# A change to a kernel

A Trainium2 kernel in raw Bass. Each change is traced through the code before it is run; then its result is given, and at the end why.

## The inputs

From the reference program:

~~~python
D_MODEL = 1024
BATCH = 1
SEQ = 1024
DEPTH = 2
N_A_LAYERS = DEPTH // 2
N_B_LAYERS = DEPTH - N_A_LAYERS
CONV_WIDTH = 31
N_HEADS = 8
HEAD_DIM = D_MODEL // N_HEADS // 2
V_DIM = 2 * HEAD_DIM
QK_WIDTH = N_HEADS * 2 * HEAD_DIM
V_WIDTH = N_HEADS * V_DIM
D_FF = -(-(8 * D_MODEL) // (3 * 256)) * 256
Q_BLOCK = 128
EPS = 1e-6
kernel_name = "yoco_conformer_diffattn_alibi"
_drawn_inputs = setup_inputs
def setup_inputs(seed: int = 0) -> dict:
    key = jax.random.key(seed)
    ks = iter(jax.random.split(key, 32))
    f32 = jnp.float32
    def nrm(shape, scale):
        return jax.random.normal(next(ks), shape, f32) * scale
    def gain(shape):
        return 1.0 + nrm(shape, 0.02)
    D = D_MODEL
    return {
        "x": nrm((BATCH, SEQ, D), 1.0),
        "conv_norm_g": gain((N_A_LAYERS, D)),
        "pw1_w": nrm((N_A_LAYERS, D, 2 * D), D ** -0.5),
        "pw1_b": nrm((N_A_LAYERS, 2 * D), 0.02),
        "dw_w": nrm((N_A_LAYERS, CONV_WIDTH, D), CONV_WIDTH ** -0.5),
        "dw_b": nrm((N_A_LAYERS, D), 0.02),
        "conv_ln_g": gain((N_A_LAYERS, D)),
        "conv_ln_b": nrm((N_A_LAYERS, D), 0.02),
        "pw2_w": nrm((N_A_LAYERS, D, D), D ** -0.5),
        "pw2_b": nrm((N_A_LAYERS, D), 0.02),
        "kv_norm_g": gain((D,)),
        "w_k": nrm((D, QK_WIDTH), D ** -0.5),
        "w_v": nrm((D, V_WIDTH), D ** -0.5),
        "attn_norm_g": gain((N_B_LAYERS, D)),
        "w_q": nrm((N_B_LAYERS, D, QK_WIDTH), D ** -0.5),
        "lambda_q1": nrm((N_B_LAYERS, HEAD_DIM), 0.1),
        "lambda_k1": nrm((N_B_LAYERS, HEAD_DIM), 0.1),
        "lambda_q2": nrm((N_B_LAYERS, HEAD_DIM), 0.1),
        "lambda_k2": nrm((N_B_LAYERS, HEAD_DIM), 0.1),
        "subln_g": gain((N_B_LAYERS, V_DIM)),
        "w_o": nrm((N_B_LAYERS, V_WIDTH, D), V_WIDTH ** -0.5),
        "ffn_norm_g": gain((DEPTH, D)),
        "ffn_w1": nrm((DEPTH, D, D_FF), D ** -0.5),
        "ffn_w3": nrm((DEPTH, D, D_FF), D ** -0.5),
        "ffn_w2": nrm((DEPTH, D_FF, D), D_FF ** -0.5),
        "final_norm_g": gain((D,)),
    }
def setup_inputs(seed=0):
    import zlib
    import numpy as np
    out = dict(_drawn_inputs(seed))
    spreads = {}
    factors = {'conv_norm_g': 3.462,
     'pw1_b': 2.898,
     'conv_ln_g': 2.968,
     'conv_ln_b': 3.198,
     'kv_norm_g': 4.477,
     'attn_norm_g': 6.401,
     'lambda_k2': 4.003,
     'subln_g': 6.205,
     'ffn_norm_g': 2.88,
     'final_norm_g': 2.812}
    for name, (base, spread) in spreads.items():
        noise = np.random.default_rng([zlib.crc32(name.encode()), seed]).standard_normal(out[name].shape)
        drawn = base * np.exp(spread * noise) if base else spread * noise
        out[name] = __import__('jax').numpy.asarray(drawn.astype(out[name].dtype))
    for name, factor in factors.items():
        out[name] = (out[name] * factor).astype(out[name].dtype)
    return out
~~~

## The kernel

This version passes the check below. Parts that the changes do not touch are left out, as marked.

~~~python
import math
from contextlib import ExitStack
from dataclasses import dataclass
import concourse.bass as bass
from concourse import mybir
F32 = mybir.dt.float32
F32R = mybir.dt.float32r
F16 = mybir.dt.float16
ALU = mybir.AluOpType
ACT = mybir.ActivationFunctionType
AX_X = mybir.AxisListType.X
P = 128
D = 1024
T = 1024
HT = 512
KC = D // P
TB = T // P
F = 2816
FC = F // P
CW = 31
PAD = CW - 1
HEADS = 8
# ... lines 23 to 26 left out
Q_SHIFT = 2.0 ** -9
MASKED = -65504.0
RING = 4
# ... lines 30 to 92 left out
def square(v, k, hf=0):
# ... lines 94 to 100 left out
ATT_SPLIT_AT, ATT_ROOT_AT = 4, 14
UP_END = F0A.blocks() - KC
FILL = [(2, 2, 2, 2), (2, 2, 1, 0), (2, 2, 2, 0), (2, 2, 1, 0), (1, 1, 2, 1), (2, 1, 2, 1), (1, 1, 2, 1), (1, 2, 2, 3)]
# ... lines 104 to 128 stand in the diff
                     ("final_norm_g", KC), ("subln_g", 1)):
    VECS[_name] = (sum(r for _, r in VECS.values()), _rows)
NVEC = sum(r for _, r in VECS.values())
DWR = CW * KC // 2
KB = 1024
X_AT = 0
S_AT = 32 * KB
G_AT = S_AT + 64 * KB
RAW_AT = G_AT + 48 * KB
W_AT = RAW_AT + 8 * KB
RSTD_AT = W_AT + 32 * KB
R_AT = RSTD_AT + 4 * KB
SMALL_AT = R_AT + 18 * KB
UP = PAD + HT
def trunk(nc, a, out):
    with ExitStack() as ctx:
        base = -(-nc.sbuf_base // 64) * 64
        def at(name, shape, dt, offset):
            return nc.alloc_sbuf_tensor_at(name, shape, dt, offset=base + offset)
        def sem(name):
            return ctx.enter_context(nc.semaphore(name))
        xrow = at("xrow", [P, TB, D], F32, X_AT)
        xT = at("xT", [P, TB, KC, P], F32, X_AT)
        Sh = at("Sh", [P, 2, KC, HT], F32R, S_AT)
        Sl = at("Sl", [P, 2, KC, HT], F32R, S_AT + 32 * KB)
# ... lines 154 to 170 left out
        G1h = at("G1h", [P, 2, 6, HT], F32R, G_AT)
        G1l = at("G1l", [P, 2, 6, HT], F32R, G_AT + 24 * KB)
        tmp1 = at("tmp1", [P, 2, 2, HT], F32, R_AT + 8 * KB)
        sq1 = at("sq1", [P, 2, HT], F32, R_AT + 4 * KB)
        ATh = at("ATh", [P, TB, 2 * P], F32R, G_AT)
        ATl = at("ATl", [P, TB, 2 * P], F32R, G_AT + 8 * KB)
        Qh = at("Qh", [P, T], F32R, G_AT + 16 * KB)
        Ql = at("Ql", [P, T], F32R, G_AT + 20 * KB)
        Kh = at("Kh", [P, T], F32R, G_AT + 24 * KB)
        Kl = at("Kl", [P, T], F32R, G_AT + 28 * KB)
        Vh = at("Vh", [P, TB, P], F32R, G_AT + 32 * KB)
        Vl = at("Vl", [P, TB, P], F32R, G_AT + 36 * KB)
        ob = at("ob", [P, HT], F32, G_AT + 40 * KB)
        rb = at("rb", [P, HT], F32, G_AT + 42 * KB)
        raw = [at(f"raw{r}", [P, KC, P], F32, RAW_AT + r * 4 * KB) for r in range(2)]
        Wh = [at(f"Wh{r}", [P, KC, P], F32R, W_AT + r * 8 * KB) for r in range(RING)]
        Wl = [at(f"Wl{r}", [P, KC, P], F32R, W_AT + r * 8 * KB + 4 * KB) for r in range(RING)]
        rstd = at("rstd", [P, 2, HT], F32, RSTD_AT)
        vS = at("vS", [P, T], F32, R_AT)
        bias = at("bias", [P, T], F16, R_AT + 4 * KB)
        sc0 = at("sc0", [P, 2, T], F32, R_AT + 6 * KB)
# ... lines 192 to 198 stand in the diff
        vec = at("vec", [P, NVEC], F32, SMALL_AT + 1024)
        small = at("small", [P, 48], F32, SMALL_AT + 1024 + 416)
        eps = small[:, 0:1]
        neg_lam = small[:, 1:2]
        sub_g = small[:, 2:3]
# ... lines 204 to 211 left out
        ps = nc.alloc_psum_tensor("ps", [P, 8, HT], F32)
# ... lines 213 to 234 left out
        w_hi = sem("w_hi")
# ... lines 236 to 241 left out
        std_ok = sem("std_ok")
# ... lines 243 to 262 left out
        add_ok = sem("add_ok")
        bias_ok = sem("bias_ok")
        pj_mm = sem("pj_mm")
        pj_ev = sem("pj_ev")
        qk_hi = sem("qk_hi")
        qk_lo = sem("qk_lo")
# ... lines 269 to 274 left out
        tr_hi = sem("tr_hi")
        tr_ev = sem("tr_ev")
        pv_mm = sem("pv_mm")
        osq_ok = sem("osq_ok")
        ov_mm = sem("ov_mm")
        ostd_ok = sem("ostd_ok")
# ... lines 281 to 287 stand in the diff
        wo_ev = sem("wo_ev")
        y_ok = sem("y_ok")
# ... lines 290 to 293 left out
        def flat(ap):
            return ap.rearrange("p a b -> p (a b)")
        Q_R, K_R, V_R = range(3)
        SLOT = {Q_R: 0, K_R: 1, V_R: 3}
# ... lines 298 to 308 stand in the diff
        def down_size(b):
            for f in (F0A, F0B, F1):
# ... lines 311 to 316 left out
        def _(sp):
            for n, (name, (at0, rows)) in enumerate(VECS.items()):
# ... lines 319 to 321 left out
                sp.dma_start(vrow[at0:at0 + rows, :], flat_src).then_inc(vec_in, 16)
            sp.dma_start(dwrow[:, :, :], a["dw_w"][0].rearrange("j (c p) -> (j c) p", p=P)
                         .rearrange("(s q) p -> q s p", s=2)).then_inc(vec_in, 16)
            for n, name in enumerate(("lambda_q1", "lambda_k1", "lambda_q2", "lambda_k2")):
                sp.dma_start(lamv[:, n, :], a[name].broadcast_to([P, HD])).then_inc(vec_in, 16)
            xin = a["x"][0].rearrange("(t p) d -> t p d", p=P)
            for t in range(2):
                sp.dma_start(xrow[:, t, :], xin[t]).then_inc(x_in[t], 16)
            def load(b, src):
                if b >= 2:
                    sp.wait_ge(w_lo, b - 1)
                sp.dma_start(raw[b % 2][:, 0:src.shape[1], :], src).then_inc(raw_in[b % 2], 16)
# ... lines 334 to 337 left out
            for n in range(KC):
                load(gate_block(n), cols(pw1, KC + n))
                load(gate_block(n) + 1, cols(pw1, n))
                if n == 0:
                    for t in range(2, TB):
                        sp.dma_start(xrow[:, t, :], xin[t]).then_inc(x_in[t], 16)
# ... lines 344 to 361 left out
            wv = a["w_v"].rearrange("(k p) n -> p k n", p=P)
            def att_load(h, r):
                if h < HEADS:
                    load(att_block(h, r), (wq, wk, wv)[r][:, :, h * P:(h + 1) * P])
            def store(h, hf):
                sp.wait_ge(o_ev, 2 * h + hf + 1)
                sp.dma_start(o_dram[h, :, hf * HT:(hf + 1) * HT], ob[:, :]).then_inc(o_out, 16)
            wo = a["w_o"][0]
            wo_heads = wo[0:(HEADS - 1) * P, :].rearrange("(k p) n -> p k n", p=P)
            for r in (Q_R, K_R, V_R):
                att_load(0, r)
            att_load(1, Q_R)
            att_load(1, K_R)
            for h in range(HEADS):
                att_load(h + 1, V_R)
                if h == HEADS - 1:
                    for n in range(2):
                        load(WO0 + n, cols(wo_heads, n))
# ... lines 380 to 392 stand in the diff
                else:
                    att_load(h + 2, Q_R)
                    att_load(h + 2, K_R)
                    store(h, 0)
            ffn(F1)
            for t in range(TB):
                sp.wait_ge(yt_ev, t + 1)
                sp.dma_start(out[0, t * P:(t + 1) * P, :], yout[:, t, :]).then_inc(stored, 16)
            sp.wait_ge(stored, 16 * TB)
        @block.gpsimd
        def _(pool):
            pool.memset(ident[:, :], 0.0).then_inc(consts, 1)
            pool.memset(ones[:, :], 1.0).then_inc(consts, 1)
            pool.memset(eps, EPS).then_inc(consts, 1)
# ... lines 407 to 410 left out
            def att_passed(h, r):
# ... lines 412 to 417 left out
                pool.tensor_tensor(raw[b % 2][:, :, :], raw[b % 2][:, :, :], g, ALU.mult).then_inc(raw_ok, 1)
# ... lines 419 to 425 left out
            pool.tensor_scalar(bt, sc1[:, :], Q_SHIFT / QK_SCALE, 0.0, ALU.mult, ALU.add).then_inc(bias_ok, 1)
            def head_bias(h):
# ... lines 428 to 430 left out
                pool.tensor_scalar(bt, bt, 0.5, 0.0, ALU.mult, ALU.add).then_inc(bias_ok, 1)
# ... lines 432 to 446 left out
        def _(act):
# ... lines 448 to 453 left out
            def root(n, hf, i, bank=5):
                act.wait_ge(sum_mm, i + 1)
                act.activation(rstd[:, hf, :], ps[:, bank, :], ACT.Sqrt, bias=eps, scale=1.0 / D).then_inc(std_ok, 1)
            def hi(b):
# ... lines 458 to 463 left out
                else:
                    act.wait_ge(raw_in[b % 2], 16 * (b // 2 + 1))
# ... lines 466 to 472 stand in the diff
                act.wait_ge(x_in[t], 16)
                act.activation(flat(sq[:, :, :]), xrow[:, t, :], ACT.Square,
                               accum_out=xss[:, t:t + 1]).then_inc(xss_ok, 1)
                act.wait_ge(xss_ok, t + 1)
                act.activation(xrs[:, t:t + 1], xss[:, t:t + 1], ACT.Sqrt, bias=eps, scale=1.0 / D).then_inc(xsd_ok, 1)
                if t == 3:
                    hi(0)
                    act.wait_ge(vec_ev, 3)
                    for k in range(KC):
                        act.wait_ge(xn_t, k + 1)
                        act.activation(Sh[:, LA, k, :], ps[:, k, :], ACT.Copy,
                                       scale=col("conv_norm_g", k)).then_inc(s_hi, 1)
                    hi(1)
            for k in range(KC):
                act.wait_ge(xn_t, KC + k + 1)
                act.activation(Sh[:, LB, k, :], ps[:, 4 + k % 4, :], ACT.Copy,
                               scale=col("conv_norm_g", k)).then_inc(s_hi, 1)
            act.wait_ge(lam_s, 2)
            act.activation(lexp, lsum, ACT.Exp).then_inc(lam_e, 1)
            def x_copies(q0):
                for q in range(q0, q0 + 4):
                    act.wait_ge(xr_t, q + 1)
                    act.activation(X(q % KC, q // KC), by_block(ps[:, 4 + q % 4, :]), ACT.Copy).then_inc(xr_ev, 1)
            for n in range(KC):
                for hf in (LA, LB):
# ... lines 498 to 501 left out
                    act.activation(tmp[:, hf, :], ps[:, 2 * hf, :], ACT.Sigmoid,
                                   bias=col("pw1_b", KC + n)).then_inc(sig_ok, 1)
# ... lines 504 to 506 left out
                act.activation(upB[:, n, 0:PAD], upA[:, n, HT:UP], ACT.Copy).then_inc(pad_ok, 1)
            def mean(hf):
                act.wait_ge(mean_mm, KC * (hf + 1))
                act.activation(mu[:, :], ps[:, 4, :], ACT.Copy, scale=1.0 / D).then_inc(mu_ok, 1)
# ... lines 511 to 534 left out
            def ffn(f, beside):
                for i, (g, what, c, b) in enumerate(f.order()):
                    hi(b + 2)
                    beside(i)
                    for j, hf in enumerate(f.halves):
# ... lines 540 to 550 left out
                        elif what == "w3":
# ... lines 552 to 554 left out
                            else:
                                act.activation(G0h[:, c, :], tmp[:, 2 + c % 2, :], ACT.Copy).then_inc(hid_hi, 1)
# ... lines 557 to 568 left out
            for n in range(KC):
                hi(PW2B + n + 2)
                act.wait_ge(x_ok, KC + n + 1)
                act.activation(by_block(Sh[:, LB, n, :]), X(n, LB), ACT.Copy,
                               scale=col("ffn_norm_g", n)).then_inc(s_hi, 1)
                squares(square(SUM_F0B, n), sq, X(n, LB), x_ok, KC + n + 1)
            root(3, LB, square(SUM_F0B, KC - 1))
            def att_high(hf, n, f):
                act.wait_ge(add_ok, f.last_added(n, 0) + 1)
                act.activation(by_block(Sh[:, hf, n, :]), X(n, hf), ACT.Copy).then_inc(s_hi, 1)
            def att_square(hf, n, f):
                squares(square(SUM_ATT_A + hf, n), sq, X(n, hf), add_ok, f.last_added(n, 0) + 1)
# ... lines 581 to 592 left out
                att_square(LB, n, F0B)
            root(5, LB, square(SUM_ATT_B, KC - 1))
            def att_split(h, r):
# ... lines 596 to 602 stand in the diff
            def wo_split(j):
                if j > KC:
                    return
                b = WO0 + j
                act.wait_ge(raw_in[b % 2], 16 * (b // 2 + 1))
                if j == KC:
                    act.wait_ge(pj_mm, 6 * HEADS)
                    act.activation(flat(Wh[3]), flat(raw[b % 2]), ACT.Copy).then_inc(w_hi, 1)
                    return
                act.wait_ge(*((pj_mm, 6 * HEADS) if j < 2 else (wo_mm, 2 * j - 2)))
                act.activation(flat(Wh[j % 2][:, 0:HEADS - 1, :]), flat(raw[b % 2][:, 0:HEADS - 1, :]),
                               ACT.Copy).then_inc(w_hi, 1)
            def split_qk(h, hf):
                cs = slice(hf * HT, (hf + 1) * HT)
                act.wait_ge(pj_ev, 6 * h + (4 if h == 0 or hf else 3))
                if h:
                    act.wait_ge(s_mm, 2 * TB * h)
                act.activation(Qh[:, cs], qS[:, cs], ACT.Copy).then_inc(qk_hi, 1)
                act.activation(Kh[:, cs], kS[:, cs], ACT.Copy).then_inc(qk_hi, 1)
            def exps(t, c):
                w = (t % TB + 1) * P
                act.wait_ge(s_ev, 2 * t + c + 1)
                v = (sc1[:, 0:w] if c else sc0[:, t % 2, 0:w])
                m = 2 * (t % 2) + c
# ... lines 627 to 642 stand in the diff
                if h == HEADS - 1 and hf:
                    act.wait_ge(o_lo, HEADS)
                elif h or hf:
                    act.wait_ge(o_out, 16 * (2 * h + hf))
# ... lines 647 to 659 stand in the diff
            def row(h, i):
                t, last = TB * h + i, h == HEADS - 1
# ... lines 662 to 672 left out
                elif not last:
# ... lines 674 to 676 left out
                if i == 0 and h:
                    out_root(h - 1, 1)
# ... lines 679 to 686 stand in the diff
                        exps(t + 1, 1)
                else:
# ... lines 689 to 695 left out
                        out_last(0)
                    if i:
# ... lines 698 to 703 stand in the diff
            exps(0, 1)
            for h in range(HEADS):
# ... lines 706 to 709 left out
            j0 = LAST_DONE[TB - 1] // 2
            wo_split(j0 + 2)
            out_last(1)
            for j in range(j0 + 1, KC):
# ... lines 714 to 716 left out
            for n in range(KC):
                for hf in F1.halves:
                    act.wait_ge(wo_ev, 4 * KC)
                    act.activation(by_block(Sh[:, hf, n, :]), X(n, hf), ACT.Copy,
                                   scale=col("ffn_norm_g", KC + n)).then_inc(s_hi, 1)
            for n in range(KC):
                for hf in F1.halves:
                    squares(square(SUM_F1, n, hf), sq1, X(n, hf), wo_ev, 4 * KC)
# ... lines 725 to 732 left out
            for t in range(TB):
                act.wait_ge(yt_mm, t + 1)
                act.activation(yout[:, t, :], flat(ps[:, 2 * (t % 4):2 * (t % 4) + 2, :]),
                               ACT.Copy).then_inc(yt_ev, 1)
        @block.vector
        def _(dve):
# ... lines 739 to 785 left out
            def conv(hf, i):
                n, i = i // CONV_OPS, i % CONV_OPS
                up, o = (upB, cvB[:, n, :]) if hf else (upA, cvA[:, n, :])
                before = (KC * hf + n) * CW
# ... lines 790 to 868 left out
            def ffn(f, beside):
# ... lines 870 to 879 left out
                for i, (g, what, c, b) in enumerate(f.order()):
# ... lines 881 to 886 left out
                    for j, hf in enumerate(f.halves):
                        r = f.result(b, j)
                        bank = r % 6 if f.nh == 2 else r % 4
# ... lines 890 to 930 left out
            def operand_low(op, hf, n, gain=None):
                dve.wait_ge(s_hi, op + 1)
                dve.scalar_tensor_tensor(by_block(Sl[:, hf, n, :]), X(n, hf), 1.0 if gain is None else gain,
                                         by_block(Sh[:, hf, n, :].bitcast(F32)), ALU.mult, ALU.subtract).then_inc(s_lo, 1)
# ... lines 935 to 950 left out
            def att_lo(h, r):
                b = att_block(h, r)
                dve.wait_ge(w_hi, b + 1)
                dve.tensor_tensor(flat(Wl[SLOT[r]]), flat(raw[b % 2]), flat(Wh[SLOT[r]]).bitcast(F32),
                                  ALU.subtract).then_inc(w_lo, 1)
            def wo_lo(j):
# ... lines 957 to 961 left out
                dve.tensor_tensor(flat(Wl[s][:, 0:n, :]), flat(raw[b % 2][:, 0:n, :]),
                                  flat(Wh[s][:, 0:n, :]).bitcast(F32), ALU.subtract).then_inc(w_lo, 1)
            def projected(h, m, turn=None):
                cs = slice(m % 2 * HT, (m % 2 + 1) * HT)
                dve.wait_ge(pj_mm, 6 * h + (m if turn is None else turn) + 1)
# ... lines 967 to 976 stand in the diff
                for n, (lo, hi, st) in enumerate(((Ql, Qh, qS), (Kl, Kh, kS))):
                    dve.wait_ge(qk_hi, 4 * h + 2 * hf + n + 1)
                    dve.tensor_tensor(lo[:, cs], st[:, cs], hi[:, cs].bitcast(F32), ALU.subtract).then_inc(qk_lo, 1)
            def score_rows(t, c):
# ... lines 981 to 987 left out
                dve.tensor_tensor_reduce(sc1[:, 0:w] if c else sc0[:, t % 2, 0:w],
                                         flat(ps[:, 2 + 2 * c:4 + 2 * c, :])[:, 0:w], bias[:, b0:b0 + w],
                                         -QK_SCALE / Q_SHIFT, 3e38, ALU.add, ALU.min, negmax[:, m:m + 1]).then_inc(s_ev, 1)
            def att_weights(t):
# ... lines 992 to 997 left out
                dve.tensor_tensor(rlam, rrow[:, 1:2], neg_lam, ALU.mult).then_inc(att_s, 1)
                dve.wait_ge(att_s, 3 * t + 2)
                dve.tensor_scalar(sc1[:, 0:w], sc1[:, 0:w], rlam, None, ALU.mult).then_inc(att_s, 1)
# ... lines 1001 to 1009 stand in the diff
                j0 = 4 * n
                nj = min(4, i + 1 - j0)
# ... lines 1012 to 1018 stand in the diff
                dve.wait_ge(ostd_ok, 2 * h + hf + 1)
                dve.reciprocal(v, v).then_inc(orec_ok, 1)
            def out_norm(h, hf):
                dve.wait_ge(orec_ok, 4 * h + 2 * hf + 2)
# ... lines 1023 to 1030 stand in the diff
                dve.scalar_tensor_tensor(Sl[:, hf, k, :], ob[:, :], sub_g, Sh[:, hf, k, :].bitcast(F32),
                                         ALU.mult, ALU.subtract).then_inc(o_lo, 1)
            def add_out(j):
                hf, n = (j % 2, j // 2) if j < 2 * KC else (j // KC - 2, j % KC)
                dve.wait_ge(wo_mm, j + 1)
                if j >= 2 * KC:
                    dve.wait_ge(wo_ev, 2 * n + hf + 1)
                dve.tensor_tensor(X(n, hf), by_block(ps[:, wo_bank(j), :]), X(n, hf), ALU.add).then_inc(wo_ev, 1)
            def evacuate(h, i, part):
# ... lines 1040 to 1046 stand in the diff
                        add_out(j)
            def row(h, i):
                t, last = TB * h + i, h == HEADS - 1
# ... lines 1050 to 1067 left out
                if i == TB - 1 and not last:
                    qk_low(h + 1, 0)
                evacuate(h, i, 2)
                if i >= 4:
                    weights_low(h, i, 1)
                if i == TB - 1 and not last:
# ... lines 1074 to 1081 stand in the diff
                        score_rows(t + 1, 1)
                else:
                    if i == 0:
# ... lines 1085 to 1091 left out
                    if i:
                        for j in range(LAST_DONE[i - 1], LAST_DONE[i]):
                            if j % 2:
                                wo_lo(j // 2 + 2)
            for turn, m in enumerate(FIRST_ORDER):
                if turn == 2:
                    recip(5, LB)
# ... lines 1099 to 1104 stand in the diff
            dve.wait_ge(bias_ok, 4)
            score_rows(0, 0)
            score_rows(0, 1)
# ... lines 1108 to 1110 left out
            j0 = LAST_DONE[TB - 1]
            for j in range(j0, 2 * KC):
                if j == j0 + 2:
# ... lines 1114 to 1116 left out
                if j == j0 + 3:
# ... lines 1118 to 1133 left out
            for hf in F1.halves:
                recip(8 + hf, hf)
                dve.wait_ge(rstd_ok, 9 + hf)
                for k in range(KC):
                    dve.scalar_tensor_tensor(X(k, hf), X(k, hf), col("final_norm_g", k), by_block(rstd[:, hf, :]),
                                             ALU.mult, ALU.mult).then_inc(y_ok, 1)
        @block.tensor
        def _(pe):
            def transpose(dst, src, m=P):
                return pe.transpose(dst, src, ident[0:m, 0:m])
# ... lines 1144 to 1149 left out
            for t in range(4):
                pe.wait_ge(xn_ok, t + 1)
                for k in range(KC):
                    ins = transpose(ps[:, k, t * P:(t + 1) * P], xn[:, t, k * P:(k + 1) * P])
                    if t == 3:
                        ins.then_inc(xn_t, 1)
            def product(dst, lh, ll, rh, rl, start, stop):
                pe.matmul(dst, ll, rh, start=start, stop=False)
                pe.matmul(dst, lh, rl, start=False, stop=False)
                return pe.matmul(dst, lh, rh, start=False, stop=stop)
            def dense(b, bank, src_h, src_l, chunks, free, value, ready=None):
# ... lines 1161 to 1163 left out
                for k in range(chunks):
                    if ready is not None:
                        ready(k)
                    ins = product(ps[:, bank, :], Wh[s][:, k, :], Wl[s][:, k, :], src_h[:, k, :], src_l[:, k, :],
# ... lines 1168 to 1182 left out
            def x_raw(q0):
                for q in range(q0, q0 + 4):
# ... lines 1185 to 1189 left out
                    for t in range(4):
                        ins = transpose(ps[:, 4 + q % 4, t * P:(t + 1) * P], xrow[:, 4 * hf + t, k * P:(k + 1) * P])
# ... lines 1192 to 1210 left out
            for k in range(KC):
# ... lines 1212 to 1216 left out
                for t in range(4):
                    ins = transpose(ps[:, 4 + k % 4, t * P:(t + 1) * P], xn[:, t, k * P:(k + 1) * P])
# ... lines 1219 to 1250 left out
            def ffn(f, op, first, beside):
                for i, (g, what, c, b) in enumerate(f.order()):
                    for j, hf in enumerate(f.halves):
                        r = f.result(b, j)
                        bank = r % 6 if f.nh == 2 else r % 4
# ... lines 1256 to 1260 left out
                        else:
# ... lines 1262 to 1264 left out
                            dense(b, bank, h, l, f.sizes[g], free, value, ready if c == 0 else None)
# ... lines 1266 to 1274 left out
            for n in range(KC):
                free, value = (add_ok, 3 * KC - 4 + n + 1) if n < 4 else (x_ok, KC + n - 3)
                dense(PW2B + n, n % 4, Sh[:, LA], Sl[:, LA], KC, free, value, s_ready(OP_LN_B * KC) if n == 0 else None)
                if n:
                    add_square(SUM_F0B, n - 1)
            add_square(SUM_F0B, KC - 1)
            def beside_f0b(i):
# ... lines 1282 to 1301 stand in the diff
                h, i = t // TB, t % TB
                qs = slice(i * P, (i + 1) * P)
                if i in (0, 4):
                    pe.wait_ge(qk_lo, 4 * h + 2 + i // 2)
                for c in range(2):
# ... lines 1307 to 1309 left out
                    for n0 in range(0, (i + 1) * P, HT):
                        n1 = min((i + 1) * P, n0 + HT)
# ... lines 1312 to 1339 stand in the diff
                i = 2 * pair + 1
# ... lines 1341 to 1349 stand in the diff
                    c0 = P if j == i else 0
                    ins = product(ps[:, 7, q0 + c0:q0 + 2 * P], Vh[:, j, :], Vl[:, j, :],
# ... lines 1352 to 1366 stand in the diff
            def out_product(u):
                j, k = u // (HEADS - 1), u % (HEADS - 1)
# ... lines 1369 to 1372 left out
                if n == 0:
                    pe.wait_ge(o_lo, k + 1)
                ins = product(ps[:, wo_bank(j), :], Wh[n % 2][:, k, :], Wl[n % 2][:, k, :], Sh[:, hf, k, :],
                              Sl[:, hf, k, :], k == 0, k == HEADS - 2)
                if k == HEADS - 2:
                    ins.then_inc(wo_mm, 1)
            def out_last(j):
# ... lines 1380 to 1382 left out
                pe.wait_ge(o_lo, k + hf + 1)
                out_free(j)
# ... lines 1385 to 1399 stand in the diff
                    scores(t + 1)
                fill(h, i, 0)
# ... lines 1402 to 1419 left out
            for turn, m in enumerate(FIRST_ORDER):
# ... lines 1421 to 1429 left out
            last = (HEADS - 1) * 2 * KC
# ... lines 1431 to 1448 left out
            for t in range(TB):
# ... lines 1450 to 1454 left out
                for k in range(KC):
                    ins = transpose(ps[:, 2 * (t % 4) + k // 4, (k % 4) * P:(k % 4 + 1) * P], xT[:, t, k, :])
# ... lines 1457 to 1475 left out
~~~

## The check

Each version is built for the chip and then run in the instruction-level simulator with its race detector on. The run must end, and the outputs must be finite and agree with the reference within bounds. A version can fail by a data race, a semaphore race, a deadlock, NaN or inf, wrong values, a read of memory that it has not written, or a refusal by the build. The simulator fills memory that was never written with NaN and refuses most reads of bytes that still belong to an earlier tile.

## Change 1, to the kernel above

~~~diff
--- before.py
+++ after.py
@@ -104,25 +104,48 @@
 LAST_FILL = [(2, 2, 2, 2), (0, 0, 0, 0), (0, 0, 2, 1), (0, 2, 1, 0), (3, 3, 3, 2), (3, 2, 3, 2), (2, 2, 3, 2),
              (0, 3, 3, 4)]
 LAST_DONE = [sum(map(sum, LAST_FILL[1:i + 1])) // (HEADS - 1) for i in range(TB)]
-def turns():
+MORDER = (5, 0, 1, 2, 3, 4)
+def projection(h, u):
+    if h == HEADS - 1 and u >= KC:
+        return ("r", (u - KC) // (HEADS - 1)), (u - KC) % (HEADS - 1), HEADS - 1
+    return ("p", h + (u >= KC), MORDER[u // KC]), u % KC, KC
+def row_parts(h, i):
+    table = LAST_FILL if h == HEADS - 1 else FILL
+    u = sum(map(sum, table[:i]))
+    for part in range(4):
+        if part == 1:
+            if i == 5:
+                yield ("o", h, 0), 0, 1
+            yield ("w", h, i, 0), 0, 1
+        if part == 2 and i < 2:
+            yield ("v", h, i), 0, 1
+        if part == 3:
+            if i == 0 and h:
+                yield ("o", h - 1, 1), 0, 1
+            if i >= 4:
+                yield ("w", h, i, 1), 0, 1
+        for n in range(table[i][part]):
+            yield projection(h, u)
+            u += 1
+def through_banks():
+    for m in (0, 2, 1, 3, 4):
+        yield ("p", 0, m), 0, 1
     for h in range(HEADS):
         for i in range(TB):
-            if i == 5:
-                yield "o", h, 0, 0
-            yield "w", h, i, 0
-            if i == 0:
-                yield "v", h, 0, 0
-                if h:
-                    yield "o", h - 1, 1, 0
-            if i == 1:
-                yield "v", h, 1, 0
-            if i >= 4:
-                yield "w", h, i, 1
-    yield "o", HEADS - 1, 1, 0
-TURN = {key: n for n, key in enumerate(turns())}
-TURN_KEYS = list(TURN)
-SPLIT_TURN = {key: n for n, key in enumerate(k for k in TURN if k[0] != "o")}
-TURN_BANKS = (6, 1)
+            yield from row_parts(h, i)
+    yield ("o", HEADS - 1, 1), 0, 1
+def plan():
+    bank, before, idle, holder = {}, {}, [0, 1, 6], {0: None, 1: None, 6: None}
+    for key, step, steps in through_banks():
+        if key not in bank:
+            bank[key] = idle.pop(0)
+            before[key] = holder[bank[key]]
+            holder[bank[key]] = key
+        if step == steps - 1:
+            idle.append(bank[key])
+    return bank, before
+BANK, BEFORE = plan()
+SPLIT_TURN = {key: n for n, key in enumerate(k for k in BANK if k[0] in "wv")}
 VECS = {}
 for _name, _rows in (("conv_norm_g", KC), ("pw1_b", 2 * KC), ("dw_b", KC), ("conv_ln_g", KC), ("conv_ln_b", KC),
                      ("pw2_b", KC), ("ffn_norm_g", 2 * KC), ("kv_norm_g", KC), ("attn_norm_g", KC),
@@ -192,7 +215,7 @@
         sc1 = at("sc1", [P, T], F32, R_AT + 14 * KB)
         qS = at("qS", [P, T], F32, W_AT + 16 * KB)
         kS = at("kS", [P, T], F32, W_AT + 20 * KB)
-        ostage = [qS, kS]
+        oback = at("oback", [P, 2, KC, HT], F32, S_AT + 32 * KB)
         o_dram = nc.dram_tensor("o_dram", (HEADS, P, T), F32, kind="Internal").ap()
         ident = at("ident", [P, P], F32, SMALL_AT)
         ones = at("ones", [P, P], F32, SMALL_AT + 512)
@@ -281,7 +304,7 @@
         orec_ok = sem("orec_ok")
         o_ev = sem("o_ev")
         o_out = sem("o_out")
-        o_in = [sem(f"o_in{r}") for r in range(2)]
+        o_in = [sem(f"o_in{k}") for k in range(HEADS - 1)]
         o_hi = sem("o_hi")
         o_lo = sem("o_lo")
         wo_mm = sem("wo_mm")
@@ -298,11 +321,8 @@
         FIRST_ORDER = (0, 2, 1, 3)
         def att_block(h, r):
             return ATT0 + 3 * h + r
-        def turn_bank(key):
-            return TURN_BANKS[TURN[key] % 2]
         def wo_bank(j):
-            j0 = LAST_DONE[TB - 1]
-            return 0 if j <= j0 else 2 + (j - j0 - 1) % 4
+            return BANK["r", j] if ("r", j) in BANK else 2 + j % 4
         w1, w3, w2 = a["ffn_w1"], a["ffn_w3"], a["ffn_w2"]
         def gate_block(n):
             return PW1 + 2 * n
@@ -380,13 +400,11 @@
                 if h:
                     store(h - 1, 1)
                 if h == HEADS - 1:
+                    sp.wait_ge(pj_mm, 6 * HEADS)
                     for k in range(HEADS - 1):
                         sp.wait_ge(o_out, 32 * (k + 1))
-                        if k < 2:
-                            sp.wait_ge(qk_lo, 4 * HEADS)
-                        else:
-                            sp.wait_ge(o_lo, k - 1)
-                        sp.dma_start(ostage[k % 2][:, :], o_dram[k]).then_inc(o_in[k % 2], 16)
+                        sp.dma_start(oback[:, :, k, :], o_dram[k].rearrange("p (a b) -> p a b", b=HT)) \
+                            .then_inc(o_in[k], 16)
                     for n in range(2, KC):
                         load(WO0 + n, cols(wo_heads, n))
                     load(WO0 + KC, wo[(HEADS - 1) * P:HEADS * P, :].rearrange("p (k n) -> p k n", n=P))
@@ -466,7 +484,7 @@
                 if b >= F1.block0 + RING or RING <= b < F1.block0:
                     act.wait_ge(mm, results_through(b - RING))
                 elif b >= F1.block0:
-                    act.wait_ge(*{0: (wo_mm, 2 * KC - 2), 1: (wo_mm, 2 * KC), 2: (o_lo, HEADS - 1), 3: (wo_mm, 4 * KC)}[s])
+                    act.wait_ge(*{0: (wo_mm, 2 * KC - 2), 1: (wo_mm, 2 * KC), 2: (qk_lo, 4 * HEADS), 3: (wo_mm, 4 * KC)}[s])
                 act.activation(flat(Wh[s][:, 0:n, :]), flat(raw[b % 2][:, 0:n, :]), ACT.Copy).then_inc(w_hi, 1)
             act.wait_ge(consts, 4)
             for t in range(TB):
@@ -596,7 +614,7 @@
                 b = att_block(h, r)
                 act.wait_ge(raw_ok, b - ATT0 + 1)
                 if h:
-                    act.wait_ge(pj_mm, 6 * h - 6 + 2 * r + 2)
+                    act.wait_ge(pj_mm, 3 if (h, r) == (1, Q_R) else 6 * h - 6 + 2 * r + 2)
                 else:
                     act.wait_ge(mm, results_through(ATT0 - 1))
                 act.activation(flat(Wh[SLOT[r]]), flat(raw[b % 2]), ACT.Copy).then_inc(w_hi, 1)
@@ -627,16 +645,16 @@
                 act.activation(v, v, ACT.Exp, bias=negmax[:, m:m + 1], scale=-1.0,
                                accum_out=rowsum[:, m:m + 1]).then_inc(e_ok, 1)
             def v_split(h, n):
-                key = "v", h, n, 0
+                key = "v", h, n
                 act.wait_ge(tr_mm, SPLIT_TURN[key] + 1)
-                act.activation(flat(Vh[:, 4 * n:4 * n + 4, :]), ps[:, turn_bank(key), :], ACT.Copy).then_inc(tr_hi, 1)
+                act.activation(flat(Vh[:, 4 * n:4 * n + 4, :]), ps[:, BANK[key], :], ACT.Copy).then_inc(tr_hi, 1)
             def weights_split(h, i, n):
                 key = "w", h, i, n
                 j0 = 4 * n
                 nj = min(4, i + 1 - j0)
                 act.wait_ge(tr_mm, SPLIT_TURN[key] + 1)
                 act.activation(ATh[:, j0:j0 + nj, (i % 2) * P:(i % 2 + 1) * P],
-                               ps[:, turn_bank(key), 0:nj * P].rearrange("p (j q) -> p j q", q=P),
+                               ps[:, BANK[key], 0:nj * P].rearrange("p (j q) -> p j q", q=P),
                                ACT.Copy).then_inc(tr_hi, 1)
             def out_square(h, hf):
                 act.wait_ge(pv_mm, 4 * h + 2 * hf + 2)
@@ -647,13 +665,11 @@
                 act.activation(ob[:, :], ps[:, 7, :], ACT.Square).then_inc(osq_ok, 1)
             def out_root(h, hf):
                 act.wait_ge(ov_mm, 2 * h + hf + 1)
-                act.activation(rb[:, :], ps[:, turn_bank(("o", h, hf, 0)), :], ACT.Sqrt, bias=eps,
+                act.activation(rb[:, :], ps[:, BANK["o", h, hf], :], ACT.Sqrt, bias=eps,
                                scale=1.0 / P).then_inc(ostd_ok, 1)
             def out_again(k):
-                act.wait_ge(o_in[k % 2], 16 * (k // 2 + 1))
-                act.wait_ge(pj_mm, 6 * HEADS)
-                act.activation(Sh[:, :, k, :], ostage[k % 2].rearrange("p (a b) -> p a b", b=HT), ACT.Copy,
-                               scale=sub_g).then_inc(o_hi, 1)
+                act.wait_ge(o_in[k], 16)
+                act.activation(Sh[:, :, k, :], oback[:, :, k, :], ACT.Copy, scale=sub_g).then_inc(o_hi, 1)
             def out_last(hf):
                 act.wait_ge(o_ev, 2 * HEADS - 1 + hf)
                 act.activation(Sh[:, hf, HEADS - 1, :], ob[:, :], ACT.Copy, scale=sub_g).then_inc(o_hi, 1)
@@ -679,8 +695,10 @@
                 if i >= 4:
                     weights_split(h, i, 1)
                 if not last:
-                    if i in (0, 2, 4):
-                        att_split(h + 1, i // 2)
+                    if i in (0, 2):
+                        att_split(h + 1, K_R + i // 2)
+                    if i == 5 and h < HEADS - 2:
+                        att_split(h + 2, Q_R)
                     if i == TB - 1:
                         split_qk(h + 1, 1)
                         exps(t + 1, 0)
@@ -698,6 +716,7 @@
                         for j in range(LAST_DONE[i - 1] // 2, LAST_DONE[i] // 2):
                             wo_split(j + 2)
             att_split(0, V_R)
+            att_split(1, Q_R)
             split_qk(0, 0)
             split_qk(0, 1)
             exps(0, 0)
@@ -967,10 +986,10 @@
                 if m < 4 and h:
                     dve.wait_ge(qk_lo, 4 * h)
                 if m < 2:
-                    dve.scalar_tensor_tensor(qS[:, cs], ps[:, 0, :], Q_SHIFT, rstd[:, m % 2, :],
+                    dve.scalar_tensor_tensor(qS[:, cs], ps[:, BANK["p", h, m], :], Q_SHIFT, rstd[:, m % 2, :],
                                              ALU.mult, ALU.mult).then_inc(pj_ev, 1)
                 else:
-                    dve.tensor_tensor((kS, vS)[m // 2 - 1][:, cs], ps[:, 0, :], rstd[:, m % 2, :],
+                    dve.tensor_tensor((kS, vS)[m // 2 - 1][:, cs], ps[:, BANK["p", h, m], :], rstd[:, m % 2, :],
                                       ALU.mult).then_inc(pj_ev, 1)
             def qk_low(h, hf):
                 cs = slice(hf * HT, (hf + 1) * HT)
@@ -1001,9 +1020,9 @@
                 dve.wait_ge(att_s, 3 * t + 3)
                 dve.scalar_tensor_tensor(p0, p0, rrow[:, 0:1], sc1[:, 0:w], ALU.mult, ALU.add).then_inc(a_ok, 1)
             def v_low(h, n):
-                key = "v", h, n, 0
+                key = "v", h, n
                 dve.wait_ge(tr_hi, SPLIT_TURN[key] + 1)
-                dve.tensor_tensor(flat(Vl[:, 4 * n:4 * n + 4, :]), ps[:, turn_bank(key), :],
+                dve.tensor_tensor(flat(Vl[:, 4 * n:4 * n + 4, :]), ps[:, BANK[key], :],
                                   flat(Vh[:, 4 * n:4 * n + 4, :]).bitcast(F32), ALU.subtract).then_inc(tr_ev, 1)
             def weights_low(h, i, n):
                 key = "w", h, i, n
@@ -1012,7 +1031,7 @@
                 qs = slice((i % 2) * P, (i % 2 + 1) * P)
                 dve.wait_ge(tr_hi, SPLIT_TURN[key] + 1)
                 dve.tensor_tensor(ATl[:, j0:j0 + nj, qs],
-                                  ps[:, turn_bank(key), 0:nj * P].rearrange("p (j q) -> p j q", q=P),
+                                  ps[:, BANK[key], 0:nj * P].rearrange("p (j q) -> p j q", q=P),
                                   ATh[:, j0:j0 + nj, qs].bitcast(F32), ALU.subtract).then_inc(tr_ev, 1)
             def out_recip(h, hf, part):
                 v = rb[:, part * (HT // 2):(part + 1) * (HT // 2)]
@@ -1023,8 +1042,7 @@
                 dve.tensor_tensor(ob[:, :], ps[:, 7, :], rb[:, :], ALU.mult).then_inc(o_ev, 1)
             def out_again_low(k):
                 dve.wait_ge(o_hi, k + 1)
-                dve.scalar_tensor_tensor(Sl[:, :, k, :], ostage[k % 2].rearrange("p (a b) -> p a b", b=HT), sub_g,
-                                         Sh[:, :, k, :].bitcast(F32), ALU.mult, ALU.subtract).then_inc(o_lo, 1)
+                dve.scalar_tensor_tensor(Sl[:, :, k, :], oback[:, :, k, :], sub_g, Sh[:, :, k, :].bitcast(F32), ALU.mult, ALU.subtract).then_inc(o_lo, 1)
             def out_last_low(hf):
                 k = HEADS - 1
                 dve.wait_ge(o_hi, k + hf + 1)
@@ -1040,7 +1058,7 @@
                 if h < HEADS - 1 or i == 0:
                     u0 = sum(map(sum, FILL[:i])) + sum(FILL[i][:part])
                     for q in range(u0 // KC, (u0 + FILL[i][part]) // KC):
-                        projected(h + (q > 0), (5, 0, 1, 2, 3, 4)[q])
+                        projected(h + (q > 0), MORDER[q])
                 else:
                     u0 = sum(map(sum, LAST_FILL[1:i])) + sum(LAST_FILL[i][:part])
                     for j in range(u0 // (HEADS - 1), (u0 + LAST_FILL[i][part]) // (HEADS - 1)):
@@ -1074,8 +1092,10 @@
                     qk_low(h + 1, 1)
                 evacuate(h, i, 3)
                 if not last:
-                    if i in (0, 2, 4):
-                        att_lo(h + 1, i // 2)
+                    if i in (0, 2):
+                        att_lo(h + 1, K_R + i // 2)
+                    if i == 5 and h < HEADS - 2:
+                        att_lo(h + 2, Q_R)
                     if i == TB - 1:
                         dve.wait_ge(bias_ok, 2 * (h + 1) + 4)
                         score_rows(t + 1, 0)
@@ -1099,6 +1119,7 @@
                     dve.wait_ge(rstd_ok, 6)
                 projected(0, m, turn)
             att_lo(0, V_R)
+            att_lo(1, Q_R)
             projected(0, 4)
             qk_low(0, 0)
             qk_low(0, 1)
@@ -1282,20 +1303,29 @@
                 if ATT_SPLIT_AT < i <= ATT_SPLIT_AT + KC:
                     add_square(SUM_ATT_A, i - ATT_SPLIT_AT - 1)
             ffn(F0B, OP_F0B, lambda r: (x_ok, 2 * KC - 4 + r + 1), beside_f0b)
+            def bank_free(key):
+                b = BEFORE[key]
+                if b is None:
+                    pe.wait_ge(add_ok, 6 * KC)
+                elif b[0] == "p":
+                    pe.wait_ge(pj_ev, 6 * b[1] + (FIRST_ORDER.index(b[2]) if b[1] == 0 and b[2] < 4 else b[2]) + 1)
+                elif b[0] == "o":
+                    pe.wait_ge(ostd_ok, 2 * b[1] + b[2] + 1)
+                elif b[0] == "r":
+                    pe.wait_ge(wo_ev, b[1] + 1)
+                else:
+                    pe.wait_ge(tr_ev, SPLIT_TURN[b] + 1)
             def project(h, m, k0, k1, turn=None):
                 slot, hf = SLOT[m // 2], m % 2
+                key = "p", h, m
                 if k0 == 0:
                     pe.wait_ge(w_lo, att_block(h, m // 2) + 1)
-                    n = 6 * h + (m if turn is None else turn)
-                    if n:
-                        pe.wait_ge(pj_ev, n)
-                    else:
-                        pe.wait_ge(add_ok, 6 * KC)
+                    bank_free(key)
                 for k in range(k0, k1):
                     if turn is not None:
                         pe.wait_ge(s_lo, (OP_ATT + hf) * KC + k + 1)
-                    ins = product(ps[:, 0, :], Wh[slot][:, k, :], Wl[slot][:, k, :], Sh[:, hf, k, :], Sl[:, hf, k, :],
-                                  k == 0, k == KC - 1)
+                    ins = product(ps[:, BANK[key], :], Wh[slot][:, k, :], Wl[slot][:, k, :], Sh[:, hf, k, :],
+                                  Sl[:, hf, k, :], k == 0, k == KC - 1)
                 if k1 == KC:
                     ins.then_inc(pj_mm, 1)
             def scores(t):
@@ -1312,28 +1342,20 @@
                         ins = product(ps[:, 2 + 2 * c + n0 // HT, 0:n1 - n0], Qh[cp, qs], Ql[cp, qs],
                                       Kh[cp, n0:n1], Kl[cp, n0:n1], True, True)
                     ins.then_inc(s_mm, 1)
-            def turn_free(key):
-                n = TURN[key] - 2
-                if n < 0:
-                    pe.wait_ge(std_ok, 6)
-                elif TURN_KEYS[n][0] == "o":
-                    pe.wait_ge(ostd_ok, 2 * TURN_KEYS[n][1] + TURN_KEYS[n][2] + 1)
-                else:
-                    pe.wait_ge(tr_ev, SPLIT_TURN[TURN_KEYS[n]] + 1)
             def v_turn(h, n):
-                key = "v", h, n, 0
+                key = "v", h, n
                 pe.wait_ge(pj_ev, 6 * h + 5 + n)
-                turn_free(key)
+                bank_free(key)
                 for j in range(4):
-                    ins = transpose(ps[:, turn_bank(key), j * P:(j + 1) * P], vS[:, (4 * n + j) * P:(4 * n + j + 1) * P])
+                    ins = transpose(ps[:, BANK[key], j * P:(j + 1) * P], vS[:, (4 * n + j) * P:(4 * n + j + 1) * P])
                 ins.then_inc(tr_mm, 1)
             def weights_turn(h, i, n):
                 key = "w", h, i, n
                 t = TB * h + i
                 pe.wait_ge(a_ok, t + 1)
-                turn_free(key)
+                bank_free(key)
                 for j in range(4 * n, min(4 * n + 4, i + 1)):
-                    ins = transpose(ps[:, turn_bank(key), (j - 4 * n) * P:(j - 4 * n + 1) * P],
+                    ins = transpose(ps[:, BANK[key], (j - 4 * n) * P:(j - 4 * n + 1) * P],
                                     sc0[:, t % 2, j * P:(j + 1) * P])
                 ins.then_inc(tr_mm, 1)
             def values(h, pair):
@@ -1341,9 +1363,9 @@
                 q0 = pair % 2 * 2 * P
                 pe.wait_ge(tr_ev, SPLIT_TURN["w", h, i, i // 4] + 1)
                 if pair == 0:
-                    pe.wait_ge(tr_ev, SPLIT_TURN["v", h, 0, 0] + 1)
+                    pe.wait_ge(tr_ev, SPLIT_TURN["v", h, 0] + 1)
                 if pair == 2:
-                    pe.wait_ge(tr_ev, SPLIT_TURN["v", h, 1, 0] + 1)
+                    pe.wait_ge(tr_ev, SPLIT_TURN["v", h, 1] + 1)
                 if pair % 2 == 0 and 2 * h + pair // 2:
                     pe.wait_ge(o_ev, 2 * h + pair // 2)
                 for j in range(i + 1):
@@ -1352,15 +1374,14 @@
                                   ATh[:, j, c0:2 * P], ATl[:, j, c0:2 * P], j == 0, j == i)
                 ins.then_inc(pv_mm, 1)
             def out_sum(h, hf):
-                key = "o", h, hf, 0
+                key = "o", h, hf
                 pe.wait_ge(osq_ok, 2 * h + hf + 1)
-                turn_free(key)
-                pe.matmul(ps[:, turn_bank(key), :], ones[:, :], ob[:, :], start=True, stop=True).then_inc(ov_mm, 1)
+                bank_free(key)
+                pe.matmul(ps[:, BANK[key], :], ones[:, :], ob[:, :], start=True, stop=True).then_inc(ov_mm, 1)
             def out_free(j):
-                j0 = LAST_DONE[TB - 1]
-                if j <= j0:
-                    pe.wait_ge(*((wo_ev, j) if j else (pj_ev, 6 * HEADS)))
-                elif j <= j0 + 4:
+                if ("r", j) in BANK:
+                    bank_free(("r", j))
+                elif j < 2 * KC and ("r", j - 4) in BANK:
                     pe.wait_ge(s_ev, 2 * HEADS * TB)
                 else:
                     pe.wait_ge(wo_ev, j - 3)
@@ -1385,15 +1406,14 @@
                 product(ps[:, wo_bank(j), :], Wh[3][:, n, :], Wl[3][:, n, :], Sh[:, hf, k, :], Sl[:, hf, k, :],
                         True, True).then_inc(wo_mm, 1)
             def fill(h, i, part):
-                last = h == HEADS - 1
-                table = LAST_FILL if last else FILL
+                table = LAST_FILL if h == HEADS - 1 else FILL
                 u0 = sum(map(sum, table[:i])) + sum(table[i][:part])
                 for u in range(u0, u0 + table[i][part]):
-                    if last and i:
+                    key, k, _ = projection(h, u)
+                    if key[0] == "r":
                         out_product(u - KC)
                     else:
-                        q, k = u // KC, u % KC
-                        project(h + (q > 0), (5, 0, 1, 2, 3, 4)[q], k, k + 1)
+                        project(key[1], key[2], k, k + 1)
             def row(h, i):
                 t = TB * h + i
                 if i < TB - 1:
~~~

### Trace

1. Hunks in order.
   - Tables: `plan()` assigns PSUM banks 0, 1, 6 to projections "p", transposes "w"/"v", sums "o" and output products "r".
   - `oback` at `S_AT + 32 * KB` replaces `ostage`.
   - `o_in` becomes seven semaphores.
   - `wo_bank` uses the plan, else banks 2 to 5.
   - SP waits `pj_mm` 48 once, then issues seven reloads.
   - The slot 2 wait becomes `qk_lo` 32.
   - Wq splitting moves to start-up for head 1 and to row 5 for head h+2. K and V move to rows 0 and 2.
   - ACT, DVE and PE index `BANK[...]`.
   - `turn_free` becomes `bank_free`.
   - `out_free` and `fill` follow the plan.

2. Unit counts. The `FILL` rows sum to 8, 5, 6, 5, 5, 6, 5, 8 = 48 = 6*KC, so head h runs p(h,5), then p(h+1,0..4). The `LAST_FILL` rows are 8, 0, 3, 3, 11, 10, 9, 10. Rows 1 to 7 give 46 units, six complete products and four steps of r6. This agrees with `LAST_DONE[7]` = 6.

3. Planner at start. p00 takes bank 0, p02 bank 1, p01 bank 6, p03 bank 0, p04 bank 1, leaving idle [6,0,1]. For p03, `bank_free` waits `pj_ev` 1 (p00 is turn 0). For p04 it waits `pj_ev` 2 (p02 is turn 1). Both match the increment order 0,2,1,3. Bank 6's first use waits `add_ok` 6*KC where the old turns waited `std_ok` 6. Could bank 6 hold a sum still being read? `root(5, LB, ...)` takes the default bank 5. The bank of the LA root is in left-out lines, so this remains a small open point.

4. Planner, head 0.
   - Row 0: p05 bank 6, w 0, v 1.
   - Row 1: p10 bank 0, w 1, v 6.
   - Row 2: w 1, then p11 bank 6 after v(0,1).
   - Row 3: w 1.
   - Row 4: p12 bank 0 after p10, w 1 and 6.
   - Row 5: o bank 1, w 6, p13 bank 1 after o(0,0), second w bank 6.
   - Row 6: w 0 and 6.
   - Row 7: p14 bank 0, w 6 and 1, leaving idle [6,1,0].

   Head 1 row 0 gives p15 6, w 1, v 0 (after p14), o(0,1) 1, leaving [0,1,6], the same state as head 0. The schedule repeats and `idle` is never empty.

5. Can p13 (row 5, part 2) wait for ever on `ostd_ok`? It precedes the second transpose of row 5. In the old order that transpose stood two turns after "o", so PE already waited for the same root before issuing it. ACT's `out_root` therefore does not depend on that transpose, and it needs only `ov_mm`, issued earlier. No printed cycle exists.

6. Planner, head 7. Row 1: w 0, v 1. Row 2: w 6, r0 bank 0. Row 4: r1 bank 6, w 1, r2 bank 1, w 0 after r0 (`wo_ev` 1, added in part 0). Row 5: o 6 after r1, w 0, r3 bank 6 after o(7,0), w 0. Row 6: r4 bank 1, w 0, w 6 after r3, r5 bank 0. Row 7: w 6, w 1 after r4, r6 bank 6. The last sum takes bank 0 after r5 (`wo_ev` 6). r3 starts in part 1, after w(5,0); its wait on `ostd_ok` 15 again needs only `ov_mm`.

7. `wo_bank` beyond the plan: j=7..11 give banks 5, 2, 3, 4, 5. Is each freed? For j=7..10, `j - 4` is 3..6, in BANK, so PE waits `s_ev` 128 and every score read is finished. j=11 waits `wo_ev` 8, the add of j=7. For j=16, `j < 2 * KC` is false and the wait is `wo_ev` 13, the add of j=12 in the same bank 2.

8. `oback` covers exactly `Sl`: [P,2,8,512] fp32, 32 KiB at the same offset. Does a reload overwrite operands still being read? `sp.wait_ge(pj_mm, 6 * HEADS)` stands before the first one, and p(7,5) is the 48th projection. The Trainium skill's TensorE page states that matmuls complete in program order, so all earlier reads of Sh and Sl have ended. `out_again` writes `Sh` only after `o_in[k]`, hence after those reads too. The removed `pj_mm` wait in ACT is covered through the DMA.

9. In-place subtraction: `out_again_low(k)` reads `oback[:, :, k, :]` and writes the same `Sl` elements. It waits `o_hi` k+1, so ACT has read them. The access patterns are the same shape and start, with both inputs in SBUF from partition 0. Chunk 7 is written by `out_last_low` and never reloaded. Each `o_in[k]` gets one 16 and is waited at 16, which fits the DMA page's rule of one semaphore per transfer in flight.

10. Reloads read `o_dram[k]` after `o_out` 32(k+1). Can the shared count be filled by a later store? The next write of `ob` waits `o_out, 16 * (2 * h + hf)`, so stores are serial up to (6,1). Closed. SP's single wait on `pj_mm` 48 needs head 7 row 0 only, and `store(6,1)` precedes it.

11. Slot 2 (qS, kS) for F1: its last readers are the head 7 splits and `qk_low(7,1)`, which reaches `qk_lo` 32. With `ostage` gone, that wait is enough.

12. Weight slots. `att_split(1, Q_R)` waits `pj_mm` 3, so turns m=0,2,1 are over and slot 0 is free. `att_split(h+2, Q_R)` waits 6h+8, which is p(h+1,1), finished in row 3 (unit 23) before row 5. K(h+1) waits 6h+4. V(h+1) waits 6h+6, which is p(h,5), finished in row 0. The sequence Q0,K0,V0,Q1 | K1,V1,Q2 | K2... keeps block order on ACT and DVE, so `w_hi` and `w_lo` counts agree.

13. SP supply. Q1 is loaded before the head loop. Q(h+2) needs `w_lo` through K(h+1), now from row 0, so it arrives before row 5. `store(h-1, 1)` lies ahead of it and needs the output work of rows 0 and 1.

14. Pool must raise `raw_ok` for Q(h+2) before row 5. If its loop put `head_bias(h+1)` first, and that waited for all of head h's scores, row 5 would deadlock, since score row 7 comes in row 6. The order is in left-out lines 432 to 446 and cannot be decided here. SP's order, which brings Q(h+2) early, is compatible with a good one.

15. Weighing: printed bank, slot and reload accesses all close. The riskiest new access is the reload over `Sl`, closed by `sp.wait_ge(pj_mm, 6 * HEADS)`. The remaining doubts are a deadlock through Pool's unseen order and bank 6's first owner. The forecast is a pass.

Verdict before the run: it passes the check (chance of passing: 72 in 100).

### Result

The version passed the check. It also gave the right result on a Trainium2 chip.

## Why change 1 passed

A near version failed with a data race:

~~~text
RaceCondition: Single-core race (core 0)
WRITE(Wh0_86) without proper synchronization with prior op READ(Wh0_86) which is PE instruction #4566, but this WRITE is only synchronized with PE instructions through #4563.
Prior Instruction I-12826 :  PE Matmult out=[dt.float32@ps_set+3072:[[4096, 128], [1, 512]]] in=[dt.float32r@Sh_51_set+4096:[[8192, 128], [1, 512]], dt.float32r@Wh0_86_set:[[1024, 128], [1, 128]]] start_tensor_calc=False stop_tensor_calc=False tile_size=(128, 128) tile_position=(0, 0) 
[cut]
~~~

From that version to this one:

~~~diff
--- before.py
+++ after.py
@@ -615,5 +615,5 @@
                 act.wait_ge(raw_ok, b - ATT0 + 1)
                 if h:
-                    act.wait_ge(pj_mm, 6 * h - 6 + 2 * r + 2)
+                    act.wait_ge(pj_mm, 3 if (h, r) == (1, Q_R) else 6 * h - 6 + 2 * r + 2)
                 else:
                     act.wait_ge(mm, results_through(ATT0 - 1))
~~~

The easiest place to break is the early write to weight slot 0. `att_split(1, Q_R)` now runs at start-up, while head 0's projections follow `FIRST_ORDER = (0, 2, 1, 3)`. Both m=0 and m=1 read slot 0 (`SLOT[m // 2]`), and m=1 is the third turn. The rule comes from the code: `pj_mm` counts turns in issue order, so slot 0 is free only at 3.

The near version used `6 * h - 6 + 2 * r + 2`, which is 2 for h=1, r=0, so only m=0 and m=2 were finished. Its message fits m=1. `ps` offset 3072 is bank 6, the plan's bank for ("p", 0, 1). `Sh` offset 4096 is half 1, chunk 0, and `Wh0` offset 0 is chunk 0. With start and stop False this is the `lh, rh` matmul that ends the first `product`. PE instruction #4566 is the third after #4563, which is likely the last `add_square` before m=1. The message cuts off the writer; it is likely the ACT copy of `att_split(1, Q_R)`.

`3 if (h, r) == (1, Q_R)` closes this. The formula holds elsewhere: for later heads, Q waits for `6 * h - 4`, the end of that slot's m=1, because `MORDER` runs 0, 1, 2, 3, 4 in order.

The trace in hindsight. Step 12 decided it: it counted "turns m=0,2,1 are over" at `pj_mm` 3, the point on which the near version failed.

Step 6 is false in several banks. It says "r2 bank 1, w 0 after r0"; the plan gives r2 bank 0 and that transpose bank 1. "w 0" twice in row 5 is bank 1. "r4 bank 1, w 0" is r4 bank 0, w 1. "r5 bank 0" is 1. "w 1 after r4" is bank 0. "The last sum takes bank 0" is bank 1, still after r5. The conclusion stands, since `bank_free` reads the true holder.

Steps 3 and 14 left bank 6's first owner and Pool's order to left-out lines; the passing run settles both for this build.

To carry over. When a buffer refill is moved earlier and waits on a shared completion count, list the real issue order of the jobs counted, the irregular first trip included, and check that the value covers the last reader of that buffer.
